# A change to a kernel

A Trainium2 kernel in raw Bass. Each change is traced through the code before it is run; then its result is given, and at the end why.

## The inputs

From the reference program:

~~~python
D_MODEL = 1024
BATCH = 1
SEQ = 256
DEPTH = 1
MEM_LEN = 256
NSA_HEAD_DIM = 64
NSA_WIDTH = D_MODEL // 2
NSA_HEADS = NSA_WIDTH // NSA_HEAD_DIM
NSA_KV_GROUPS = 2
NSA_Q_PER_KV = NSA_HEADS // NSA_KV_GROUPS
CMP_BLOCK = 32
CMP_STRIDE = 16
CMP_HIDDEN = 2 * NSA_HEAD_DIM
SLC_BLOCK = 64
SLC_TOPN = 16
SLC_QBLOCK = 64
WIN = 512
WIN_QBLOCK = 128
FORCE_SCORE = 1e4
HG_DK = 128
HG_DV = HG_DK
HG_HEADS = (D_MODEL - NSA_WIDTH) // HG_DK
HG_CHUNK = 64
XA_HEADS = 4
XA_HEAD_DIM = D_MODEL // XA_HEADS
PEER_HEADS = 8
PEER_NKEYS = 128
PEER_N_EXPERTS = PEER_NKEYS * PEER_NKEYS
PEER_DKEY = 128
PEER_TOPK = 16
PEER_TOKEN_BLOCK = 128
IN_SPLITS = (NSA_WIDTH,) + (NSA_KV_GROUPS * NSA_HEAD_DIM,) * 6 + (NSA_HEADS * 3,) + (HG_HEADS * HG_DK, HG_HEADS * HG_DK, HG_HEADS * HG_DV, HG_HEADS * HG_DV)
IN_COLS = sum(IN_SPLITS)
LN_EPS = 1e-5
NEG_INF = -1e30
DEEPNORM_ALPHA = (2.0 * DEPTH) ** 0.25
DEEPNORM_BETA = (8.0 * DEPTH) ** -0.25
_drawn_inputs = setup_inputs
def setup_inputs(seed: int = 0) -> dict:
    key = jax.random.key(seed)
    ks = jax.random.split(key, 18)
    def nrm(k, shape, scale):
        return jax.random.normal(k, shape, jnp.float32) * scale
    D = D_MODEL
    return {
        'x': nrm(ks[0], (BATCH, SEQ, D), 1.0),
        'mem': nrm(ks[1], (BATCH, MEM_LEN, D), 1.0),
        'w_in': nrm(ks[2], (DEPTH, D, IN_COLS), D ** -0.5),
        'cmp_pos': nrm(ks[3], (DEPTH, 2, CMP_BLOCK, NSA_HEAD_DIM), 0.1),
        'cmp_w1': nrm(ks[4], (DEPTH, 2, CMP_BLOCK * NSA_HEAD_DIM, CMP_HIDDEN), (CMP_BLOCK * NSA_HEAD_DIM) ** -0.5),
        'cmp_w2': nrm(ks[5], (DEPTH, 2, CMP_HIDDEN, NSA_HEAD_DIM), CMP_HIDDEN ** -0.5),
        'hgrn_lb_logits': nrm(ks[6], (DEPTH + 1, HG_HEADS, HG_DK), 0.5),
        'hgrn_norm_w': 1.0 + nrm(ks[7], (DEPTH, HG_HEADS, HG_DV), 0.02),
        'w_out': nrm(ks[8], (DEPTH, D, D), D ** -0.5 * DEEPNORM_BETA),
        'xa_wq': nrm(ks[9], (DEPTH, D, D), D ** -0.5),
        'xa_wkv': nrm(ks[10], (DEPTH, D, 2 * D), D ** -0.5),
        'xa_wo': nrm(ks[11], (DEPTH, D, D), D ** -0.5 * DEEPNORM_BETA),
        'peer_wq': nrm(ks[12], (DEPTH, D, PEER_HEADS * PEER_DKEY), D ** -0.5),
        'peer_subkeys': nrm(ks[13], (DEPTH, PEER_HEADS, 2, PEER_NKEYS, PEER_DKEY // 2), (PEER_DKEY // 2) ** -0.5),
        'peer_down': nrm(ks[14], (DEPTH, PEER_N_EXPERTS, D), D ** -0.5),
        'peer_up': nrm(ks[15], (DEPTH, PEER_N_EXPERTS, D), DEEPNORM_BETA),
        'ln_g': 1.0 + nrm(ks[16], (DEPTH, 3, D), 0.02),
        'ln_b': nrm(ks[17], (DEPTH, 3, D), 0.02),
    }
def setup_inputs(seed=0):
    import zlib
    import numpy as np
    out = dict(_drawn_inputs(seed))
    spreads = {}
    factors = {'hgrn_norm_w': 3.239}
    for name, (base, spread) in spreads.items():
        noise = np.random.default_rng([zlib.crc32(name.encode()), seed]).standard_normal(out[name].shape)
        drawn = base * np.exp(spread * noise) if base else spread * noise
        out[name] = jnp.asarray(drawn.astype(out[name].dtype))
    for name, factor in factors.items():
        out[name] = (out[name] * factor).astype(out[name].dtype)
    return out
~~~

## The kernel

This version passes the check below. Parts that the changes do not touch are left out, as marked.

~~~python
import numpy as np
import concourse.bass as bass
import concourse.mybir as mybir
FP32 = mybir.dt.float32
F32R = mybir.dt.float32r
BF16 = mybir.dt.bfloat16
F16 = mybir.dt.float16
U32 = mybir.dt.uint32
U16 = mybir.dt.uint16
ACT = mybir.ActivationFunctionType
ALU = mybir.AluOpType
AX = mybir.AxisListType
P = 128
D = 1024
S = 256
NT = S // P
KD = D // P
HD = 64
NH = 8
G = 2
REP = NH // G
CB, CS = 32, 16
NC = (S - CB) // CS + 1
HH = 4
XH = 4
PH = 8
TOPK = 16
NK = 128
E_TILES = NK * NK // P
ALPHA = 2.0 ** 0.25
EPS = 1e-5
VG = 2 * P + 3 * NH
RUNS = [("kc", "T", 0, 1), ("vc", "T", 0, 1), ("ks", "T", 0, 1), ("kw", "T", 0, 1), ("q", "T", 0, 4),
# ... lines 34 to 36 left out
OUTPUT_TILES = {"wo": [(0, 0), (0, 2), (1, 0), (0, 4), (0, 6), (1, 2), (1, 4), (1, 6)],
                "xo": [(0, 0), (1, 0), (0, 2), (0, 4), (0, 6), (1, 2), (1, 4), (1, 6)]}
JOINT, CROSS_JOINT = 3, 6
# ... lines 40 to 61 left out
TILES, AT, USES = plan()
N1 = len(TILES)
DEPTH = 4
EARLY = 8
FIRST, WARM = 2, 28
LAST = 8
RING = 5
GATE_SCALE = 2.0 ** 15
HALF = E_TILES // 2
TOK = 8
GROUPS = S // TOK
VECTOR_READS = ("wo", "xo")
def consumers():
    count, out = 0, []
    for name, kind, i, k0, m, cols, first, last, use in TILES:
        if first:
            if name in VECTOR_READS:
                for t in range(NT):
                    out.append((1, 2 * i + t + 1 if name == "wo" else 4 + i + 2 * t + 1))
                continue
            if name == "pq":
                for t in range(NT):
                    out.append((0, count + i + 2 * t + 1))
                continue
            for _ in range(1 if kind == "T" else NT):
                count += 1
                out.append((0, count))
    return out
TAKEN = consumers()
def banks():
    where = []
    for name, kind, i, k0, m, cols, first, last, use in TILES:
        if first:
            for t in range(1 if kind == "T" else NT):
                home = {("wo", 0): 2, ("wo", 1): 4, ("xo", 1): 4, ("pq", 1): 4}.get((name, i))
                where.append((use + t) % 2 if home is None else home + t)
    before = [max((v for v in range(u) if where[v] == where[u]), default=None) for u in range(len(where))]
    return where, before
BANK, BEFORE = banks()
FIRST_HALVES = [n for n, (name, *_, last, use) in enumerate(TILES) if name in VECTOR_READS and last]
UNITS = []
for pair in range(REP // 2):
    UNITS += [(b, pair, t) for b in range(2) for t in range(NT)] + [(2, pair, 0)]
XU = len(UNITS)
def order():
    out = []
    n = 0
    def gemm(k):
        nonlocal n
        for _ in range(k):
            out.append(("gemm", n))
            if AT["hf"] <= n < AT["hf"] + HH:
                out.append(("decay", n - AT["hf"]))
            n += 1
    def bare(k):
        nonlocal n
        for _ in range(k):
            out.append(("bare", n))
            if AT["hf"] <= n < AT["hf"] + HH:
                out.append(("decay", n - AT["hf"]))
            n += 1
    gemm(AT["vg"])
    out.append(("blocks", 0))
    gemm(AT["hq"] - n)
    out += [("hidden", 0), ("scores", 0)]
    gemm(1)
    out.append(("gelu", 0))
    gemm(1)
    last = XU - 1
    for u in range(last + 1):
        out.append(("weigh", u))
        if u < 2:
            gemm(1)
        else:
            out.append(("feed_lo", n - 1))
        bare(1)
        if u >= 2:
            out.append(("level", (u - 2, 0)))
        out.append(("turn_probs", u))
        if u < last:
            out.append(("scores", u + 1))
        if u == 0:
            out.append(("compressed", 0))
        out.append(("feed_lo", n - 1))
        if u in (6, 7):
            out.append(("silu", u - 6))
        bare(1)
        assert u != 1 or n == AT["hv"]
        if u == 0:
            out.append(("feed_lo", n - 1))
        if u >= 2:
            out.append(("level", (u - 2, 1)))
        out.append(("values", u))
        if UNITS[u][0] == 2:
            out.append(("gather", UNITS[u][1]))
    out.append(("feed_lo", n - 1))
    gemm(1)
    out += [("level", (8, 0)), ("read_out", 0)]
    gemm(1)
    out += [("read_out", 1), ("rms", 0), ("rms", 1)]
    gemm(AT["wo"] + 2 - n)
    out += [("turn", 0), ("turn", 1), ("turn_lo", 0), ("turn_lo", 1)]
    gemm(KD - JOINT - 2)
    joint = range(n, n + JOINT)
    n += JOINT
    out += [("joint", joint[0]), ("norm", (0, 0))] + [("feed", m) for m in joint] + [("feed_lo", m) for m in joint[:2]]
    late = range(n, n + 4)
    n += 4
    out += [("bare", late[0]), ("turn", 2), ("norm", (0, 1)), ("bare", late[1]), ("feed_lo", joint[2]), ("bare", late[2]),
            ("turn", 3), ("turn_lo", 2), ("feed_lo", late[0]), ("turn_lo", 3), ("bare", late[3])]
    out += [("feed_lo", m) for m in late[1:]]
    assert n == AT["xq"]
    gemm(AT["xq"] - n)
    for stage in range(XH + 2):
        first = n
        bare(1)
        if 0 <= stage - 1 < XH:
            out.append(("cross_weigh", stage - 1))
        bare(1 if stage < XH else 0)
        out += [("feed_lo", m) for m in range(first, n)]
        out += [(what, stage - lag) for lag, what in ((2, "cross_values"), (1, "cross_probs"), (0, "cross_scores"))
                if 0 <= stage - lag < XH]
    assert n == AT["pq"] - CROSS_JOINT
    joint = range(n, n + CROSS_JOINT)
    n += CROSS_JOINT
    out += [("part", (m, 0)) for m in joint]
    out += [("feed", m) for m in joint[:4]] + [("feed_lo", m) for m in joint[:4]] + [("norm", (1, 0))]
    out += [("part", (m, 1)) for m in joint[:4]] + [("feed", m) for m in joint[4:]]
    out += [("turn", 4), ("half", 1)] + [("feed_lo", m) for m in joint[4:]] + [("turn_lo", 4)]
    out += [("part", (m, 1)) for m in joint[4:]]
    query = range(n, n + KD)
    n += KD
    assert n == N1
    out += [("feed", query[0]), ("moments", (1, 1)), ("feed", query[1]), ("feed_lo", query[0]), ("scale", (1, 1, 0)),
            ("feed_lo", query[1]), ("scale", (1, 1, 1))]
    out += [("feed", m) for m in query[2:4]] + [("feed_lo", m) for m in query[2:4]]
    out += [("part", (m, 0)) for m in query[:6]] + [("query", (0, 0)), ("turn", 5), ("turn_lo", 5)]
    out += [("part", (m, 0)) for m in query[6:]] + [("query", (1, 0))]
    out += [("part", (m, 1)) for m in query[:4]] + [("query", (0, 1)), ("turn_query", (0, 0)), ("part", (query[4], 1)),
            ("turn_query", (0, 1)), ("feed", query[4]), ("part", (query[5], 1)), ("route", 0), ("feed", query[5]),
            ("part", (query[6], 1)), ("route", 1), ("part", (query[7], 1)), ("query", (1, 1)), ("turn_query", (1, 0)),
            ("feed", query[6]), ("feed", query[7]), ("route", 2)]
    return out
ORDER = order()
DOWN, UP = N1, N1 + E_TILES
ALL = N1 + 2 * E_TILES
POOL_FROM, POOL_TO = N1, N1 + 30
DECODE = 8
WIDE = [j for j in range(48, 121) if j < HALF or j > 100 and j % 3]
APART = 16
SD = S - APART
APART_GROUP = SD // TOK
APART_AT = [52 + 3 * k for k in range(APART)]
APART_END = 100
ROWS, X_ALL = 4, 3
ROWS_AT = E_TILES - 4 * (ROWS + X_ALL)
def slot(n):
    if n < N1:
        return n % EARLY
    if UP + E_TILES - LAST <= n < UP + E_TILES - LAST + EARLY - RING:
        return RING + n - (UP + E_TILES - LAST)
    return (n - N1 + N1 % EARLY - (EARLY - RING if n >= UP + E_TILES - LAST else 0)) % RING
def act_slot(j):
    return j % 4 + (4 if j >= E_TILES - 4 else 0)
def slots():
    held, count, before, arrived = {}, [0] * EARLY, [], []
    for n in range(ALL):
        q = slot(n)
        before.append(held.get(q))
        held[q] = n
        count[q] += 16 if n >= FIRST else 0
        arrived.append(count[q])
    return before, arrived
SLOT_BEFORE, ARRIVED = slots()
def hi_slot(n):
    q = (n - AT["xo"]) % (2 * DEPTH)
    if AT["xo"] <= n < N1 and q >= DEPTH:
        return q
    if UP + E_TILES - LAST <= n < UP + E_TILES - 4:
        return 2 * DEPTH + n % DEPTH
    return n % DEPTH
def hi_slots():
    held, before = {q: AT["xo"] - 1 for q in range(DEPTH, 2 * DEPTH)}, []
    for n in range(ALL):
        before.append(held.get(hi_slot(n)))
        held[hi_slot(n)] = n
    return before
HI_BEFORE = hi_slots()
def table_order():
    out = []
    g = 0
    for j in range(E_TILES):
        out.append(("down", j))
        if j == 0:
            out += [("turn_query", (1, 1)), ("route", 3)]
        elif j < 3:
            out += [("route", 2 * j + 2), ("route", 2 * j + 3)]
        if j == 30:
            out.append(("softmax", 0))
        if j >= 22 and j % 2 == 0 and (j - 22) // 2 < DECODE:
            out.append(("decode", (j - 22) // 2))
        if j == 44:
            out.append(("index", 0))
        if 0 < g <= GROUPS and out[-2] == ("gates", g - 1):
            out.append(("apply", g - 1))
        if g < GROUPS and j >= HALF + g * 15 // 8:
            out.append(("gates", g))
            g += 1
        if j == E_TILES - 3:
            out += [("act", 0), ("act", 1)]
    out += [("act", 2), ("act", 3)]
    for j in range(E_TILES):
        out.append(("up", j) if j < E_TILES - LAST else ("last", j))
        while g < 2 * GROUPS and j >= (g - GROUPS) * 39 // 20:
            out.append(("gates", g))
            g += 1
        if j + 4 < E_TILES - 4:
            out.append(("act", j + 4))
        if j == E_TILES - LAST:
            out += [("act", E_TILES - 4 + i) for i in range(4)] + [("late", E_TILES - 1)]
    assert g == 2 * GROUPS
    return out
TABLE_ORDER = table_order()
def late_tiles(j):
    first = E_TILES - LAST + 2 * (j + DEPTH - (E_TILES - LAST))
    return range(max(first, E_TILES - LAST), min(first + 2, E_TILES - 1))
class Steps:
    def __init__(self, engine, semaphore):
        self.engine, self.semaphore, self.count = engine, semaphore, 0
    def __call__(self, instruction):
        instruction.then_inc(self.semaphore, 1)
        self.count += 1
        return self.count
    def wait(self, count=None):
        self.engine.wait_ge(self.semaphore, self.count if count is None else count)
def build(nc, a):
    from contextlib import ExitStack
    ctx = ExitStack()
    with ctx:
        base = -(-nc.sbuf_base // 32) * 32
        place = {"at": base}
        def sb(name, shape, dt=FP32, at=None):
            size = int(np.prod(shape[1:])) * {FP32: 4, F32R: 4, BF16: 2, F16: 2, U32: 4}[dt]
            size = -(-size // 32) * 32
            where = place["at"] if at is None else at
            if at is None:
                place["at"] += size
            return nc.alloc_sbuf_tensor_at(name, shape, dt, offset=where)
        def ps(name, shape, dt=FP32):
            return ctx.enter_context(nc.psum_tensor(name, shape, dt))
        def sem(name):
            return ctx.enter_context(nc.semaphore(name))
        ident = sb("ident", [P, P])
        identb = sb("identb", [P, P], BF16)
        x2 = sb("x2", [P, NT, D])
        B_at = place["at"]
        b_two = sb("b_two", [P, 2, KD, S], F32R)
        b_hi, b_lo = b_two[:, 0], b_two[:, 1]
        hi = [sb(f"hi{i}", [P, D], F32R) for i in range(DEPTH)]
        raw, lo = [], []
        def raw_slot(i):
            at = place["at"]
            raw.append(sb(f"raw{i}", [P, D]))
            lo.append(sb(f"lo{i}", [P, D], F32R, at=at))
        for i in range(RING):
            raw_slot(i)
        R_at = place["at"]
        H = sb("H", [P, E_TILES, S])
        late_at = place["at"]
        route_s = sb("route_s", [P, PH * NT, 2 * NK], at=R_at + (E_TILES - 16) * S * 4)
        place["at"] = R_at + 80 * S * 4
        unit_w = sb("unit_w", [P, NT, 2, NK])
        unit_m = sb("unit_m", [P, NT, 2, TOPK])
        unit_c = sb("unit_c", [P, NT, TOPK, TOPK])
        unit_v = sb("unit_v", [P, NT, TOPK * TOPK])
        ranked_i = sb("ranked_i", [P, PH * NT, 2, TOPK], U32)
        ranked_f = sb("ranked_f", [P, PH * NT, 2, TOPK, 2], F16)
        picked_p = sb("picked_p", [P, PH * NT * TOPK], U32)
        picked_ab = sb("picked_ab", [P, 2, PH * NT * TOPK], U32)
        picked_f = sb("picked_f", [P, 2, PH * NT * TOPK], F16)
        picked_e = sb("picked_e", [P, 2, PH * NT, TOPK // 2, 2 * TOPK], F16)
        assert place["at"] <= R_at + (E_TILES - 16) * S * 4
        place["at"] = late_at
        chosen = sb("chosen", [P, 2, PH * NT, TOPK])
        chosen_s = sb("chosen_s", [P, PH * NT, TOPK])
        i1T = sb("i1T", [P, S], F16)
        i2T = sb("i2T", [P, S], F16)
        gT = sb("gT", [P, S])
        g_two = sb("g_two", [P, GROUPS, 2, TOK], F16)
        g_hi, g_lo = g_two[:, :, 0, :], g_two[:, :, 1, :]
        iota16 = sb("iota16", [P, TOPK, 2], F16)
# ... lines 353 to 357 left out
        one2 = [sb(f"one2_{i}", [P, TOK // 2, NK, 2], F16) for i in range(2)]
        same1 = sb("same1", [P, TOK // 2, HALF, 2], F16)
        one1 = [sb(f"one1_{i}", [P, 2, TOK // 2, HALF, 2], F16) for i in range(2)]
        one1_hi, one1_lo = ([one1[i][:, c] for i in range(2)] for c in range(2))
        act_at = place["at"]
        place["at"] += 1024
        one1_end = sb("one1_end", [P, TOK // 2, HALF, 2], BF16)
        expert = sb("expert", [P, APART], U32)
        dots = sb("dots", [P, APART])
        rest_g = sb("rest_g", [P, APART])
        apart_g = [sb(f"apart_g{i}", [P, APART], BF16) for i in range(3)]
        rows = [sb(f"rows{i}", [P, D], at=R_at + (ROWS_AT + 4 * i) * S * 4) for i in range(ROWS)]
        x_all = [sb(f"x_all{i}", [P, D], at=R_at + (ROWS_AT + 4 * (ROWS + i)) * S * 4) for i in range(X_ALL)]
        assert place["at"] <= nc.sbuf_usable_end, place["at"] - nc.sbuf_usable_end
        ln_last = sb("ln_last", [P, 2, D], at=B_at)
# ... lines 373 to 381 left out
        H_REUSED = (place["at"] - R_at) // (S * 4)
# ... lines 383 to 438 left out
        QF = sb("QF", [P, HH, S])
        KB = sb("KB", [P, HH, S])
# ... lines 441 to 507 left out
        apart_x, expert_ready, products, dots_done, apart_gelu = (
            sem("apart_x"), sem("expert_ready"), sem("products"), sem("dots_done"), sem("apart_gelu"))
        rows_in = [sem(f"rows_in{i}") for i in range(ROWS)]
        x_all_in = [sem(f"x_all_in{i}") for i in range(X_ALL)]
        dve_step, silu_ready = sem("dve_step"), sem("silu_ready")
        first_half, third_quarter = sem("first_half"), sem("third_quarter")
        block = ctx.enter_context(nc.Block())
        def unit(u):
            b, pair, t = UNITS[u]
            return b, pair, t, REP if b < 2 else G * NT * 2, P * (t + 1) if b < 2 else NC
        TURNED = (1, 2, 4, 6, 8, 10)
        def turned_out(i, b):
            return psG[i][:] if i < 2 else turned_bank(i)[:, b * 512:(b + 1) * 512]
        def turned_bank(i):
            return psT if i in (2, 5) else psO
        def pair_of(p):
            return (p_hi[:], p_lo[:]) if p == 0 else (o_hi[:, 2:4, :], o_lo[:, 2:4, :])
        def later_half(columns, L):
            return columns.rearrange("p (n b l) -> p n b l", b=2, l=L)[:, :, 1, :]
        def cross_half(h):
            return slice(h % 2 * 512, h % 2 * 512 + 512)
# ... lines 529 to 556 left out
        def _(pool):
# ... lines 558 to 586 left out
            pool.wait_ge(norm_ready, 2 * NT)
            pool.dma_start(a["apart"], x2[P - APART:P, NT - 1, :]).then_inc(apart_x, 16)
            pool.wait_ge(expert_ready, 1)
            pool.wait_ge(apart_x, 16)
            for k in range(APART):
                pool.wait_ge(tile_used, DOWN + APART_AT[k] - 6)
                if k >= ROWS:
                    pool.wait_ge(dots_done, k - ROWS + 1)
                pool.indirect_dma_start(rows[k % ROWS][:], None, a["down_rows"],
                                        bass.IndirectOffsetOnAxis(expert[:, k:k + 1], 0))\
                    .then_inc(rows_in[k % ROWS], 16)
                pool.wait_ge(tile_used, DOWN + APART_AT[k] - 5)
                if k >= X_ALL:
                    pool.wait_ge(products, k - X_ALL + 1)
                pool.dma_start(x_all[k % X_ALL][:], a["apart"][k:k + 1, :].broadcast_to([P, D]))\
                    .then_inc(x_all_in[k % X_ALL], 16)
            pool.wait_ge(h_out, E_TILES)
            for i, name in enumerate(("ln_g", "ln_b")):
                pool.dma_start(ln_last[:, i, :], a[name][2:3, :].broadcast_to([P, D])).then_inc(ln_in, 16)
        @block.scalar
        def _(act):
            def split(n):
                act.wait_ge(raw_in[slot(n)], ARRIVED[n])
                if n == UP + E_TILES - LAST:
                    act.wait_ge(act_lo, H_REUSED)
                if HI_BEFORE[n] is not None:
                    act.wait_ge(tile_used, HI_BEFORE[n] + 1)
                act.activation(hi[hi_slot(n)][:], raw[slot(n)][:], ACT.Copy).then_inc(hi_done, 1)
            def take(n):
                name, kind, i, k0, m, cols, first, last, use = TILES[n]
                if not last or name in VECTOR_READS:
                    return
                act.wait_ge(tile_used, n + 1)
# ... lines 620 to 657 left out
            def take_probsT(u):
                b, g, t, heads, keys = unit(u)
                act.wait_ge(turned, u + 1)
                if u:
                    act.wait_ge(pv_done, u)
                if b == 2:
                    act.activation(probsT[0:NC, 0:heads * P], psT[0:NC, 0:heads * P], ACT.Copy).then_inc(probsT_ready, 1)
                else:
                    w = heads * P * (keys // P)
                    act.activation(probsT[:, 0:w], psT[:, 0:w], ACT.Copy).then_inc(probsT_ready, 1)
            def take_query(i):
                half, t = i
                act.wait_ge(query_turned, half * NT + t + 1)
                act.activation(qryT[:, 4 * half:4 * half + 4, t * P:(t + 1) * P],
                               (psT, psS)[half][:, t * 512:(t + 1) * 512].rearrange("p (k c) -> p k c", c=P), ACT.Copy)\
                    .then_inc(query_ready, 1)
            def take_scores(h):
                for u in range(h * NT, (h + 1) * NT):
                    act.wait_ge(score_done, u + 1)
                    act.activation(route_s[:, u % NT * PH + h, :],
                                   (psO, psT)[u % 4 // 2][:, u % 2 * 512:u % 2 * 512 + S], ACT.Copy).then_inc(score_out, 1)
            def cross_exps(h):
                act.wait_ge(cross_max, h + 1)
                if h >= 2:
                    act.wait_ge(cross_turned, h - 1)
                else:
                    act.wait_ge(turned, XU)
                for t in range(NT):
                    at = h % 2 * 512 + t * S
                    last = act.activation(probs[:, at:at + S], psS[:, at:at + S], ACT.Exp,
                                          bias=neg_max[:, h % 2, t:t + 1], scale=(D // XH) ** -0.5,
                                          accum_out=row_sum[:, h % 2, t:t + 1])
                last.then_inc(cross_exp, 1)
            def cross_take(h):
                act.wait_ge(cross_turned, h + 1)
                if h >= 2:
                    act.wait_ge(cross_valued, h - 1)
                else:
                    act.wait_ge(pv_done, XU)
                act.activation(probsT[:, cross_half(h)], psT[:, 0:512], ACT.Copy).then_inc(cross_probsT, 1)
# ... lines 698 to 788 left out
            for what, j in TABLE_ORDER:
                if what == "down":
                    act.wait_ge(tile_used, DOWN + j + 1)
                    if j in WIDE:
                        act.activation(H[:, j, 0:SD], psG[j % 2][:, S:S + SD], ACT.Copy).then_inc(h_low, 1)
                    if j - 1 in WIDE:
                        act.wait_ge(h_sum, WIDE.index(j - 1) + 1)
                        act.activation(H[:, j - 1, 0:SD], H[:, j - 1, 0:SD], ACT.Gelu).then_inc(h_out, 1)
                    if j not in WIDE:
                        act.activation(H[:, j, 0:SD], psG[j % 2][:, 0:SD], ACT.Gelu).then_inc(h_out, 1)
                    split(DOWN + j + DEPTH)
                    if j - 1 in APART_AT:
                        k = APART_AT.index(j - 1)
                        act.wait_ge(products, k + 1)
                        act.activation(rows[k % ROWS][:], rows[k % ROWS][:], ACT.Copy, accum_out=dots[:, k:k + 1])\
                            .then_inc(dots_done, 1)
                    if j == APART_END:
                        act.wait_ge(dots_done, APART)
                        act.activation(dots[:], dots[:], ACT.Gelu).then_inc(apart_gelu, 1)
                elif what == "turn_query":
# ... lines 809 to 820 left out
                elif what == "act":
                    if j == 0:
                        act.wait_ge(gated, GROUPS)
                    if j == HALF:
                        act.wait_ge(gated, 2 * GROUPS)
                    if 4 <= j < E_TILES - 4:
                        act.wait_ge(tile_used, UP + j - 3)
# ... lines 828 to 839 left out
        def _(dve):
            step = Steps(dve, dve_step)
            def rest(n):
                if POOL_FROM <= n < POOL_TO or n >= ALL:
                    return
                dve.wait_ge(hi_done, n + 1)
                dve.tensor_tensor(lo[slot(n)][:], raw[slot(n)][:], hi[hi_slot(n)][:].bitcast(FP32), ALU.subtract)\
                    .then_inc(lo_done, 1)
# ... lines 848 to 865 left out
            def variance(t, st, m, eps=EPS):
                dve.bn_aggr(m[:, t, :], st[:, t, :, :].rearrange("p c s -> p (c s)")).then_inc(dve_step, 1)
                step.count += 1
                step.wait()
                dve.tensor_scalar(m[:, t, 1:2], m[:, t, 1:2], eps, None, ALU.add).then_inc(var_ready, 1)
            def normalize(w, t, z, m, sd, rs, gb, halves=range(2)):
                dve.wait_ge(ln_in, 32 * (w + 1))
                for h in halves:
                    half, ready = ((slice(0, D // 2), half_ready), (slice(D // 2, D), norm_ready))[h]
                    step(dve.scalar_tensor_tensor(out=z[:, half], in0=z[:, half], scalar=m[:, t, 0:1], in1=gb[:, 0, half],
                                                  op0=ALU.subtract, op1=ALU.mult))
                    if ready is half_ready:
                        dve.wait_ge(std_ready, 3 + w * NT + t)
                        step(dve.reciprocal(rs[:, t, 0:1], sd[:, t, 0:1]))
                    step.wait()
                    dve.scalar_tensor_tensor(out=z[:, half], in0=z[:, half], scalar=rs[:, t, 0:1], in1=gb[:, 1, half],
                                             op0=ALU.mult, op1=ALU.add).then_inc(ready, 1)
# ... lines 883 to 903 left out
            def cross_maxima(h):
                dve.wait_ge(cross_scored, h + 1)
                step(dve.tensor_reduce(row_max[:, 0:NT], psS[:, cross_half(h)].rearrange("p (t n) -> p t n", n=S),
                                       AX.X, ALU.max))
                step.wait()
                dve.tensor_scalar(neg_max[:, h % 2, 0:NT], row_max[:, 0:NT], -(D // XH) ** -0.5, None, ALU.mult)\
                    .then_inc(cross_max, 1)
            def cross_weigh(h):
                dve.wait_ge(cross_exp, h + 1)
                step(dve.reciprocal(coef[:, 0:NT], row_sum[:, h % 2, 0:NT]))
                step.wait()
                both = probs[:, cross_half(h)].rearrange("p (t n) -> p t n", n=S)
                dve.tensor_tensor(both, both, coef[:, 0:NT].unsqueeze(2).broadcast_to([P, NT, S]), ALU.mult)\
                    .then_inc(cross_weighed, 1)
# ... lines 918 to 942 left out
            def gather(p):
                dve.wait_ge(pair_hi, p + 1)
                high, low = pair_of(p)
                dve.tensor_tensor(low, psO[:, 0:512].rearrange("p (j n) -> p j n", n=S), high.bitcast(FP32), ALU.subtract)\
                    .then_inc(pair_lo, 1)
# ... lines 948 to 982 left out
            LOWEST = -3.0e38
# ... lines 984 to 1021 left out
            for what, i in ORDER:
# ... lines 1023 to 1090 left out
                                      b_hi[:, 2 * i:2 * i + 2, :].bitcast(FP32), ALU.subtract).then_inc(cross_lo, 1)
                elif what == "decay":
                    dve.wait_ge(act_took, TAKEN[TILES[AT["hf"] + i][8]][1])
                    f = Fa[:, i * S:(i + 1) * S]
                    step(dve.tensor_scalar(f, f, lb[:, 5, i:i + 1], lb[:, 7, i:i + 1], ALU.mult, ALU.add))
                    step.wait()
                    step(dve.tensor_scalar(KB[:, i, :], f, -1.0, 1.0, ALU.mult, ALU.add))
                    step.wait()
                    dve.tensor_tensor(QF[:, i, :], f, hq[:, i, :], ALU.mult).then_inc(decay_ready, 1)
                elif what == "level" and i[0] < 8:
                    j, t = i
                    dve.wait_ge(level_done, 2 * j + t + 1)
                    if j == 0:
                        dve.wait_ge(att_zero, 1)
                        dve.wait_ge(mask_in, 16)
                    else:
                        dve.wait_ge(level_merged, 2 * j + t - 1)
                    if j == 7:
                        dve.tensor_copy(att[0:64, :, t, 64:P], psM[0:64, :].rearrange("p (n t) -> p n t", t=P)[:, :, 64:P])\
                            .then_inc(level_merged, 1)
                    elif j == 0:
                        dve.copy_predicated(att[:, :, t, :],
                                            level_mask[:, j, :].bitcast(U16).unsqueeze(1).broadcast_to([P, HH, P]),
                                            psM.rearrange("p (n t) -> p n t", t=P)).then_inc(level_merged, 1)
                    else:
                        L = 1 << (j - 1)
                        dve.copy_predicated(
                            att[:, :, t, :].rearrange("p h (n b l) -> p h n b l", b=2, l=L)[:, :, :, 1, :],
                            later_half(level_mask[:, j, :].bitcast(U16), L).unsqueeze(1)
                            .broadcast_to([P, HH, 64 // L, L]),
                            psM.rearrange("p (h t) -> p h t", t=P)[:, :, 0:64].rearrange("p h (n l) -> p h n l", l=L))\
                            .then_inc(level_merged, 1)
                    if t == 1 and j >= 1:
                        L = 1 << (j - 1)
                        n = HH * S // (2 * L)
                        F, F2 = (Fa, Fb) if j % 2 else (Fb, Fa)
                        fe = F[:, 0:2 * n].rearrange("p (n b) -> p n b", b=2)
                        if j == 1:
                            dve.wait_ge(decay_ready, HH)
                        else:
                            dve.wait_ge(factors_ready, j - 1)
                        q2 = QF[:].rearrange("p h t -> p (h t)").rearrange("p (n b l) -> p n b l", b=2, l=L)[:, :, 1, :]
                        k2 = KB[:].rearrange("p h t -> p (h t)").rearrange("p (n b l) -> p n b l", b=2, l=L)[:, :, 0, :]
                        dve.tensor_tensor(q2, q2, fe[:, :, 0].unsqueeze(2).broadcast_to([P, n, L]), ALU.mult)
                        dve.tensor_tensor(k2, k2, fe[:, :, 1].unsqueeze(2).broadcast_to([P, n, L]), ALU.mult)
                        dve.tensor_tensor(F2[:, 0:n], fe[:, :, 0], fe[:, :, 1], ALU.mult).then_inc(factors_ready, 1)
                elif what == "rms":
                    dve.wait_ge(read_out_ready, i + 1)
                    o3 = oh[:, i, :].rearrange("p (h e) -> p h e", e=P)
                    t3 = probs[:, i * 512:(i + 1) * 512].rearrange("p (h e) -> p h e", e=P)
                    sd, rs = std[:, i, :], rstd[:, i, :]
                    step(dve.tensor_tensor(t3, o3, o3, ALU.mult))
                    step.wait()
                    step(dve.tensor_reduce(sd, t3, AX.X, ALU.add))
                    step.wait()
                    dve.tensor_scalar(sd, sd, 1.0 / P, EPS, ALU.mult, ALU.add).then_inc(var_ready, 1)
                    dve.wait_ge(silu_ready, NT)
                    step(dve.tensor_tensor(oh[:, i, :], oh[:, i, :], hg[:, i, :], ALU.mult))
                    dve.wait_ge(std_ready, i + 1)
                    step(dve.reciprocal(rs, sd))
                    step.wait()
                    dve.tensor_tensor(o3, o3, rs.unsqueeze(2).broadcast_to([P, HH, P]), ALU.mult).then_inc(rec_ready, 1)
                elif what == "turn_lo":
                    t = i % 2
                    dst, rounded = (o_lo, o_hi) if i < 4 else (b_lo, b_hi)
                    for b in range(2) if i >= 2 else (1,):
                        dve.wait_ge(turn_hi, TURNED[i] + (b - 1 if i >= 2 else 0))
                        dve.tensor_tensor(dst[:, 4 * b:4 * b + 4, t * P:(t + 1) * P],
                                          turned_out(i, b).rearrange("p (k c) -> p k c", c=P),
                                          rounded[:, 4 * b:4 * b + 4, t * P:(t + 1) * P].bitcast(FP32), ALU.subtract)\
                            .then_inc(turn_lo, 1)
                elif what == "half":
                    add_residual(FIRST_HALVES[2], (i,))
                elif what in ("norm", "moments"):
                    w, t = i
                    for n in FIRST_HALVES[2 * w:2 * w + 2]:
                        if n >= (AT["wo"] + KD, AT["pq"])[w] - (JOINT, CROSS_JOINT)[w] and (w, t, n) != (1, 1, FIRST_HALVES[2]):
                            add_residual(n, (t,))
                    step.wait()
                    variance(t, stats, mv)
                    if what == "norm":
                        normalize(w, t, (x1, x2)[w][:, t, :], mv, std, rstd, ln_gb)
                elif what == "scale":
                    w, t, half = i
                    normalize(w, t, (x1, x2)[w][:, t, :], mv, std, rstd, ln_gb, (half,))
            for h in range(3, PH):
                route(h)
            step.wait()
            step(dve.tensor_copy(gate_z[:], chosen_s[:, :, 0]))
            step(dve.tensor_scalar(picked_ab[:, 0, :], picked_p[:], 4, None, ALU.logical_shift_right))
            step(dve.tensor_scalar(picked_ab[:, 1, :], picked_p[:], 15, None, ALU.bitwise_and))
            step.wait()
            dve.tensor_tensor(chosen_s[:], chosen_s[:], gate_z[:].unsqueeze(2).broadcast_to([P, PH * NT, TOPK]),
                              ALU.subtract).then_inc(shifted, 1)
            step(dve.tensor_copy(ranked_f[:].rearrange("p u c a b -> p (u c a) b"),
                                 ranked_i[:].rearrange("p u c a -> p (u c a)").unsqueeze(2)
                                 .broadcast_to([P, PH * NT * 2 * TOPK, 2])))
            step(dve.tensor_copy(picked_f[:], picked_ab[:]))
            step.wait()
            def decode(i):
                c, first = i // 4, i // 2 % 2 * PH
                units = slice(first, first + PH)
                rows = PH * TOPK // 2
                e = picked_e[:, c, units].rearrange("p u k a -> p (u k) a")
                if i % 2 == 0:
                    step(dve.tensor_tensor(e.rearrange("p n (a b) -> p n a b", b=2),
                                           iota16[:].unsqueeze(1).broadcast_to([P, rows, TOPK, 2]),
                                           picked_f[:, c, first * TOPK:(first + PH) * TOPK]
                                           .rearrange("p (n b) -> p n b", b=2).unsqueeze(2)
                                           .broadcast_to([P, rows, TOPK, 2]), ALU.is_equal))
                    step.wait()
                    step(dve.tensor_tensor(picked_e[:, c, units], picked_e[:, c, units],
                                           ranked_f[:, units, c].rearrange("p u a b -> p u (a b)").unsqueeze(2)
                                           .broadcast_to([P, PH, TOPK // 2, 2 * TOPK]), ALU.mult))
                    return
                for half in (16, 8, 4):
                    step.wait()
                    step(dve.tensor_tensor(e[:, :, 0:half], e[:, :, 0:half], e[:, :, half:2 * half], ALU.add))
                step.wait()
                step(dve.tensor_tensor(chosen[:, c, units, :].rearrange("p u k -> p (u k)")
                                       .rearrange("p (n b) -> p n b", b=2), e[:, :, 0:2], e[:, :, 2:4], ALU.add))
            def gate_weights():
                dve.wait_ge(gate_exp, 1)
                step(dve.tensor_reduce(gate_z[:], chosen_s[:], AX.X, ALU.add))
                step.wait()
                step(dve.reciprocal(gate_z[:], gate_z[:]))
                step.wait()
                dve.tensor_tensor(chosen_s[:], chosen_s[:], gate_z[:].unsqueeze(2).broadcast_to([P, PH * NT, TOPK]),
                                  ALU.mult).then_inc(gate_ready, 1)
            def one_hot(g):
                half, t0, s = g // GROUPS, g % GROUPS * TOK, g % 2
                if g >= 2:
                    dve.wait_ge(gates_done, g - 1)
                if g >= 1:
                    dve.wait_ge(one_ready, g)
                if g == GROUPS:
                    dve.wait_ge(gates_done, g)
                def pairs(x, n, t0=t0):
                    return x[:, t0:t0 + TOK].rearrange("p (k b) -> p k b", b=2).unsqueeze(2)\
                        .broadcast_to([P, TOK // 2, n, 2])
                def columns(c0, n):
                    return iota[:, c0:c0 + n, :].unsqueeze(1).broadcast_to([P, TOK // 2, n, 2])
                if t0 >= SD:
                    def wide_range(x):
                        return x[:].bitcast(BF16)
                    same = wide_range(same1)
                    dve.tensor_tensor(wide_range(one2[s]), columns(0, NK), pairs(i2T, NK), ALU.is_equal)
                    step(dve.tensor_tensor(same, columns(half * HALF, HALF), pairs(i1T, HALF), ALU.is_equal))
                    step.wait()
                    dve.tensor_tensor(wide_range(one1_hi[s]), same, pairs(apart_g[0], HALF, t0 - SD), ALU.mult)
                    step(dve.tensor_tensor(wide_range(one1_lo[s]), same, pairs(apart_g[1], HALF, t0 - SD), ALU.mult))
                    step.wait()
                    dve.tensor_tensor(same if s else one1_end[:], same, pairs(apart_g[2], HALF, t0 - SD), ALU.mult)\
                        .then_inc(one_ready, 1)
                    return
                dve.tensor_tensor(one2[s][:], columns(0, NK), pairs(i2T, NK), ALU.is_equal)
                step(dve.tensor_tensor(same1[:], columns(half * HALF, HALF), pairs(i1T, HALF), ALU.is_equal))
                step.wait()
                dve.tensor_tensor(one1[s][:], same1[:].unsqueeze(1).broadcast_to([P, 2, TOK // 2, HALF, 2]),
                                  g_two[:, g % GROUPS].rearrange("p c (k b) -> p c k b", b=2).unsqueeze(3)
                                  .broadcast_to([P, 2, TOK // 2, HALF, 2]), ALU.mult).then_inc(one_ready, 1)
            def apply_gates(g):
                half, t0, s = g // GROUPS, g % GROUPS * TOK, g % 2
                if g % GROUPS == 0:
                    dve.wait_ge(h_out, (half + 1) * HALF)
                dve.wait_ge(gates_done, g + 1)
                h = H[:, half * HALF:(half + 1) * HALF, t0:t0 + TOK]
                if t0 >= SD:
                    dve.tensor_copy(h, psO[:, s * 512:(s + 1) * 512].rearrange("p (k j) -> p j k", k=TOK)).then_inc(gated, 1)
                    return
                dve.tensor_tensor(h, psO[:, s * 512:(s + 1) * 512].rearrange("p (k j) -> p j k", k=TOK), h, ALU.mult)\
                    .then_inc(gated, 1)
            def add_low(j):
                dve.wait_ge(h_low, WIDE.index(j) + 1)
                dve.tensor_tensor(H[:, j, 0:SD], psG[j % 2][:, 0:SD], H[:, j, 0:SD], ALU.add).then_inc(h_sum, 1)
            def product(k):
                dve.wait_ge(rows_in[k % ROWS], 16 * (k // ROWS + 1))
                dve.wait_ge(x_all_in[k % X_ALL], 16 * (k // X_ALL + 1))
                dve.tensor_tensor(rows[k % ROWS][:], rows[k % ROWS][:], x_all[k % X_ALL][:], ALU.mult).then_inc(products, 1)
            def apart_gates():
                dve.wait_ge(apart_gelu, 1)
                step(dve.tensor_tensor(rest_g[:], dots[:], gT[:, SD:S], ALU.mult))
                for i in range(3):
                    step.wait()
                    step(dve.tensor_copy(apart_g[i][:], rest_g[:]))
                    if i < 2:
                        step.wait()
                        step(dve.tensor_tensor(rest_g[:], rest_g[:], apart_g[i][:], ALU.subtract))
                step.wait()
            for what, j in TABLE_ORDER:
                if what == "down":
                    if j - 1 in WIDE:
                        add_low(j - 1)
                    rest(DOWN + j + 3)
                    if j in APART_AT:
                        product(APART_AT.index(j))
                    if j == APART_END:
                        apart_gates()
                elif what == "up":
                    if j + 3 < E_TILES - LAST:
                        rest(UP + j + 3)
                    if j + DEPTH >= E_TILES - LAST:
                        for late in late_tiles(j):
                            rest(UP + late)
                elif what == "late":
                    rest(UP + j)
                elif what == "decode":
                    decode(j)
                    if j == DECODE - 1:
                        gate_weights()
                elif what == "index":
                    dve.wait_ge(index_out, 4)
                    dve.scalar_tensor_tensor(out=expert[:], in0=i1T[:, SD:S], scalar=float(NK), in1=i2T[:, SD:S],
                                             op0=ALU.mult, op1=ALU.add).then_inc(expert_ready, 1)
                    step(dve.tensor_tensor(g_lo, gT[:].rearrange("p (g k) -> p g k", k=TOK), g_hi, ALU.subtract))
                    step.wait()
                    one_hot(0)
                elif what == "gates":
                    if j + 1 < 2 * GROUPS:
                        one_hot(j + 1)
                    if j >= GROUPS:
                        apply_gates(j)
                elif what == "apply":
                    apply_gates(j)
                elif what == "act":
                    dve.wait_ge(act_hi, j + 1)
                    dve.tensor_tensor(a_lo[act_slot(j)][:], H[:, j, :], a_hi[act_slot(j)][:].bitcast(FP32), ALU.subtract)\
                        .then_inc(act_lo, 1)
            for t in range(NT):
                if t == 0:
                    dve.wait_ge(first_half, len(FIRST_HALVES) + 1)
                for c in range(2):
                    if t == 1:
                        dve.wait_ge((third_quarter, tile_used)[c], (1, N1 + 2 * E_TILES - LAST + 1)[c])
                    z = x2[:, t, c * 512:(c + 1) * 512]
                    step(dve.scalar_tensor_tensor(out=z, in0=z, scalar=ALPHA * GATE_SCALE,
                                                  in1=(psS, psT)[t][:, c * 512:(c + 1) * 512],
                                                  op0=ALU.mult, op1=ALU.add))
                    step.wait()
                    step(dve.bn_stats(stats2[:, t, c, :], z))
                step.wait()
                variance(t, stats2, mv2, EPS * GATE_SCALE ** 2)
                normalize(2, t, x2[:, t, :], mv2, std2, rstd2, ln_last)
        @block.tensor
        def _(pe):
            def three(out, hi_l, lo_l, hi_r, lo_r, start, stop):
                pe.matmul(out, hi_l, hi_r, start=start, stop=False)
                pe.matmul(out, hi_l, lo_r, start=False, stop=False)
                return pe.matmul(out, lo_l, hi_r, start=False, stop=stop)
            def lo_wait(n):
                if POOL_FROM <= n < POOL_TO:
                    pe.wait_ge(lo_pool, n - POOL_FROM + 1)
                else:
                    pe.wait_ge(lo_done, n + 1 if n < POOL_FROM else n + 1 - (POOL_TO - POOL_FROM))
            def gemm(n):
                name, kind, i, k0, m, cols, first, last, use = TILES[n]
                act_hi_t, act_lo_t = (b_hi, b_lo) if name in ("mk", "mv", "xo", "pq") else (o_hi, o_lo)
                if n >= FIRST:
                    lo_wait(n)
                if name == "mk" and i == 0:
                    pe.wait_ge(split_lo, 5)
                turned_in = 0
                if name == "wo" and i == 0 and k0 < 4:
                    pe.wait_ge(pair_lo, k0 // 2 + 1)
                if name == "xq" and i == 0 or name == "wo" and (i, k0) == (0, 4):
                    turned_in = TURNED[2 * ("wo", "xq").index(name) + 1]
                if name == "xo" and i == 0:
                    pe.wait_ge(cross_lo, k0 // 2 + 1)
                if first:
                    for u in range(use, use + (1 if kind == "T" else NT)):
                        if BEFORE[u] is not None:
# ... lines 1362 to 1419 left out
            def turn_query(i):
                half, t = i
                pe.wait_ge(act_took, TAKEN[TILES[AT["pq"] + 4 * half][8] + t][1])
                pe.wait_ge(turn_lo, TURNED[5])
                for h in range(4):
                    mm = pe.transpose((psT, psS)[half][:, t * 512 + h * P:t * 512 + (h + 1) * P],
                                      q_tok[:, half * NT + t, h * P:(h + 1) * P], ident[:])
                mm.then_inc(query_turned, 1)
            def route(h):
                if h == 0:
                    pe.wait_ge(subk_in, 48)
                pe.wait_ge(query_ready, NT if h < 4 else 2 * NT)
                for u in range(h * NT, (h + 1) * NT):
                    if u >= 4:
                        pe.wait_ge(score_out, u - 3)
                    t = u % NT
                    pe.matmul((psO, psT)[u % 4 // 2][:, u % 2 * 512:u % 2 * 512 + S],
                              qryT[:, h, t * P:(t + 1) * P], subk[:, h, :], start=True, stop=True).then_inc(score_done, 1)
# ... lines 1438 to 1501 left out
            def cross_scores(h):
                pe.wait_ge(act_took, TAKEN[TILES[AT["xq"] + 2 * h + 1][8]][1])
                if h >= 2:
                    pe.wait_ge(cross_exp, h - 1)
                else:
                    pe.wait_ge(turn_lo, TURNED[3])
                for t in range(NT):
                    at = h % 2 * 512 + t * S
                    for kk in range(2):
                        mm = pe.matmul(psS[:, at:at + S], xq[:, 2 * h + kk, t * P:(t + 1) * P],
                                       xk[:, 2 * h + kk, :], start=kk == 0, stop=kk == 1)
                mm.then_inc(cross_scored, 1)
            def cross_probs(h):
                pe.wait_ge(cross_weighed, h + 1)
                if h:
                    pe.wait_ge(cross_probsT, h)
                for t in range(NT):
                    for kb in range(2):
                        mm = pe.transpose(psT[:, (t * 2 + kb) * P:(t * 2 + kb + 1) * P],
                                          probs[:, h % 2 * 512 + t * S + kb * P:h % 2 * 512 + t * S + (kb + 1) * P],
                                          ident[:])
                mm.then_inc(cross_turned, 1)
            def cross_values(h):
                pe.wait_ge(cross_probsT, h + 1)
                if h >= 2:
                    pe.wait_ge(cross_lo, h - 1)
                turned_probs = probsT[:, cross_half(h)].rearrange("p (t k n) -> p t k n", t=NT, k=2)
                for d in range(2):
                    at = h % 2 * 512 + d * S
                    for kb in range(2):
                        mm = pe.matmul(psO[:, at:at + S].rearrange("p (t n) -> p t n", t=NT),
                                       xv[:, kb, (2 * h + d) * P:(2 * h + d + 1) * P], turned_probs[:, :, kb, :],
                                       start=kb == 0, stop=kb == 1)
                mm.then_inc(cross_valued, 1)
# ... lines 1536 to 1538 left out
            for what, i in ORDER:
# ... lines 1540 to 1583 left out
                elif what == "level":
# ... lines 1585 to 1592 left out
                    for h in range(HH):
# ... lines 1594 to 1602 left out
                        else:
                            L = 1 << (j - 1)
# ... lines 1605 to 1645 left out
            def down(j):
                n = DOWN + j
                lo_wait(n)
                if j - 2 in WIDE:
                    pe.wait_ge(h_sum, WIDE.index(j - 2) + 1)
                elif j >= 2:
                    pe.wait_ge(h_out, j - 1)
                wh = hi[hi_slot(n)][:].rearrange("p (k c) -> p k c", c=P)
                wl = lo[slot(n)][:].rearrange("p (k c) -> p k c", c=P)
                for k in range(KD):
                    if j in WIDE:
                        pe.matmul(psG[j % 2][:].rearrange("p (b n) -> p b n", b=2)[:, :, 0:SD], wh[:, k, :],
                                  b_two[:, :, k, 0:SD], start=k == 0, stop=False)
# ... lines 1659 to 1664 left out
            def gates(g):
# ... lines 1666 to 1671 left out
                out = psO[:, s * 512:(s + 1) * 512].rearrange("p (k j) -> p k j", k=TOK)
                for k in range(TOK) if g % GROUPS >= APART_GROUP else ():
                    two = one2[s][:].bitcast(BF16)[:, k // 2, :, k % 2]
                    parts3 = (one1_hi[s][:].bitcast(BF16), one1_lo[s][:].bitcast(BF16), same1[:].bitcast(BF16) if s else one1_end[:])
                    for i in range(3):
                        mm = pe.matmul(out[:, k, :], two, parts3[i][:, k // 2, :, k % 2], start=i == 0, stop=i == 2)
                for k in range(TOK) if g % GROUPS < APART_GROUP else ():
                    pe.matmul(out[:, k, :], one2[s][:, k // 2, :, k % 2], one1_hi[s][:, k // 2, :, k % 2], start=True, stop=False)
                    mm = pe.matmul(out[:, k, :], one2[s][:, k // 2, :, k % 2], one1_lo[s][:, k // 2, :, k % 2], start=False, stop=True)
# ... lines 1681 to 1732 left out
def tile_of(w):
    return w.reshape(KD, P, P).transpose(1, 0, 2).reshape(P, D)
# ... lines 1735 to 1767 left out
def kernel(x, mem, w_in, cmp_pos, cmp_w1, cmp_w2, hgrn_lb_logits, hgrn_norm_w, w_out,
# ... lines 1769 to 1796 left out
    aps = {k: nc.dram_tensor(f"in_{k}", v.shape, mybir.dt.from_np(v.dtype), kind="ExternalInput").ap()
           for k, v in arrays.items()}
    aps["apart"] = nc.dram_tensor("apart_x", (APART, D), FP32, kind="Internal").ap()
    aps["out"] = nc.dram_tensor("out_x", (S, D), FP32, kind="ExternalOutput").ap()
# ... lines 1801 to 1804 left out
~~~

## The check

Each version is built for the chip and then run in the instruction-level simulator with its race detector on. The run must end, and the outputs must be finite and agree with the reference within bounds. A version can fail by a data race, a semaphore race, a deadlock, NaN or inf, wrong values, a read of memory that it has not written, or a refusal by the build. The simulator fills memory that was never written with NaN and refuses most reads of bytes that still belong to an earlier tile. The race detector takes semaphore waits and drains, with what follows from them, as order. Queue order serves between TensorE's matmuls and transposes, except in the row-tile case below; on another engine it does not order a compute instruction's write after an earlier compute instruction's read, whatever the distance. It also counts as data races, when nothing orders them, two engines on one PSUM bank and 32-partition quadrant, reads included; two matmuls from different row tiles of one tiling mode into one bank and quadrant; and two Pool instructions in which different Q7 cores both read or both write the same 16 partitions, the cores being counted from each operand's start partition. A wait on an engine's compute instruction covers its earlier compute instructions. Most reads of SBUF or PSUM bytes last written under another tensor's name are refused, padding included.

## Change 1, to the kernel above

~~~diff
--- before.py
+++ after.py
@@ -207,13 +207,13 @@
 ALL = N1 + 2 * E_TILES
 POOL_FROM, POOL_TO = N1, N1 + 30
 DECODE = 8
-WIDE = [j for j in range(48, 121) if j < HALF or j > 100 and j % 3]
-APART = 16
+WIDE = [j for j in range(48, HALF)]
+APART = 24
 SD = S - APART
 APART_GROUP = SD // TOK
-APART_AT = [52 + 3 * k for k in range(APART)]
-APART_END = 100
-ROWS, X_ALL = 4, 3
+APART_AT = [50 + 13 * k // 5 for k in range(APART)]
+APART_END = 113
+ROWS, X_ALL = 2, 2
 ROWS_AT = E_TILES - 4 * (ROWS + X_ALL)
 def slot(n):
     if n < N1:
~~~

### Trace

1. Hunk, in order.
- `WIDE` becomes 48..63. It indexes `h_low`, `h_sum` and the `psG` layout.
- `APART` 16→24 gives `SD` = 232 and `APART_GROUP` = 29. It resizes `expert`, `dots`, `rest_g`, `apart_g` and DRAM `apart_x`.
- `APART_AT` = 50 + 13k//5 and `APART_END` = 113 move the products and gates.
- `ROWS, X_ALL` = 2, 2 puts `ROWS_AT` at 112 and resizes the `rows_in`/`x_all_in` rings.

2. `WIDE`: both sides count by `WIDE.index(j)`. First trip j=48: Activation increments `h_low` to 1, and `add_low(48)` at DVE j=49 waits for 1. Last trip j=63: count 16, `h_sum` 16. Tile 64 takes the branch `if j not in WIDE`, writing `H[:, 64, 0:232]` directly. The moving operand spans 2×232 = 464 columns, under 512. Counts agree.

3. Aliasing. `rows0` covers H tiles 112..115, `rows1` 116..119, `x_all` 120..127. `APART_AT` runs 50, 52, 55, 57, 60, 63, ..., 107, 109. The last product is at DVE j=109 and the last dot at Activation j=110; H tile 112 is first written by Activation at j=112. That write is issued after the dot, whose wait on `products` 24 covers the DVE reads; the last dot on `rows0`, at j=108, is covered by Activation's `tile_used` wait at j=112, since PE's `down(112)` waits for `h_out` 111. Earlier holder `route_s` starts at tile 112 too; Pool waits `expert_ready`, a DVE increment after all routing reads. Closed.

4. Can the two-slot ring block? k=2 needs `dots_done` ≥ 1 (Activation j=51) and `products` ≥ 1 (DVE j=50), while product(2) is at j=55. k=12 (j=81) needs `dots_done` 11, given at j=77. k=23 (j=109) needs `dots_done` 22, given at j=105. `rest(DOWN + j + 3)` comes before `product`, so PE stays fed. `rows_in` reaches 16*(k//2+1), one transfer in flight per slot. No cycle.

5. Are the apart gates in time? `apart_gates()` is at DVE j=113, after the gelu at Activation j=113. `one_hot(29)`, the first with t0=232 ≥ SD, is issued at `("gates", 28)`: 64 + 28*15//8 = 116. Its slice of `apart_g` is 0:8, and group 31 reads 16:24 of 24. In range and after the writes.

6. Operands: `x2[104:128]` is a DMA source, so partition 104 is no engine start problem. `expert[:, k:k+1]` is written for all 24 columns. Space: three fp32/U32 tiles go from 64 to 96 bytes and three BF16 ones from 32 to 64, 192 bytes in all; the total cannot be formed from the printed lines.

7. Which buffer holds the third gate part? `dve.tensor_tensor(same if s else one1_end[:], ...)`: odd groups keep it in `same1`, even groups in `one1_end`. PE reads it by `same1[:].bitcast(BF16) if s else one1_end[:]`. Formerly the apart groups were 30 (s=0) and 31 (s=1). Now they are 29 (s=1), 30 (s=0), 31 (s=1).

8. Who protects `same1` after an odd apart group? For group 31 the next is 32, and `if g == GROUPS: dve.wait_ge(gates_done, g)` waits for 32, covering gates(31). For group 29 the next is 30: the waits are `gates_done` ≥ 29, covering gates 0..28 only, and `one_ready` ≥ 30, a DVE increment. Then `tensor_tensor(same, columns(...), pairs(i1T, HALF), ALU.is_equal)` writes `same1`. Gates(29) on PE reads `same1` for k=0..7 with i=2, and may start once `one_ready` is 30.

9. Does another DVE wait cover gates(29)? `one_hot(30)` is at `("gates", 29)`, j = 64 + 54 = 118. Before it DVE meets apply 28 (`gates_done` 29) and `rest(DOWN+121)` (`hi_done`). The latter leads back through Activation's `tile_used` waits on tiles already finished, all before gates(29). Apply 29, with `gates_done` 30, comes after. Part of PE's `gates` is left out, but a wait on PE cannot hold DVE back unless DVE waits on its result, and none is printed. Nothing orders the write after the read.

10. Middle and last trips: group 30 keeps its part in `one1_end`, which `one_hot(31)` does not write. Group 61 followed by 62 repeats the fault in the second half; 63 has no successor. Normal groups do not let PE read `same1`.

11. Weighing: rings, aliasing and counts hold. The DVE write of `same1` in `one_hot(30)` against PE's gates(29) read is unordered on every schedule. Wrong gate values could follow, but the race is met first. The forecast is a data race on SBUF `same1`.

Verdict before the run: it fails with a data race (chance of passing: 4 in 100).

### Result

The version failed with a data race.

~~~text
RaceCondition: Single-core race (core 0)
WRITE(same1_91) without proper synchronization with prior op READ(same1_91) which is PE instruction #4918, but this WRITE is only synchronized with PE instructions through #4891.
Prior Instruction I-11111 :  PE Matmult out=[dt.float32@psO_set+512:[[1024, 128], [1, 64]]] in=[dt.bfloat16@same1_91_set:[[512, 128], [2, 64]], dt.bfloat16@one2_1_90_set:[[1024, 128], [2, 128]]] start_tensor_calc=False stop_tensor_calc=True tile_size=(128, 128) tile_position=(0, 0) 
Current Instruction I-4716 : DVE TensorTensor out=[dt.bfloat16@same1_91_set:[[512, 128], [1, 512]]] in=[dt.float16@iota_88_set:[[256, 128], [0, 4], [1, 128]], dt.float16@i1T_81_set+240:[[256, 128], [2, 4], [0, 64], [1, 2]]] op=AluOpType.is_equal  update:S[dve_step]++1
~~~

## Trying a fix

Step 8 found this fault: the DVE WRITE I-4716 is the `is_equal` into `same1` in `one_hot(30)`. The READ is PE #4918, a third-part matmul of gates(29), while DVE is synchronized only through #4891. A `gates_done` wait is needed there, and for group 62.

~~~diff
--- before.py
+++ after.py
@@ -1224,5 +1224,5 @@
                 if g >= 1:
                     dve.wait_ge(one_ready, g)
-                if g == GROUPS:
+                if g == GROUPS or g % 2 == 0 and g % GROUPS > APART_GROUP:
                     dve.wait_ge(gates_done, g)
                 def pairs(x, n, t0=t0):
~~~

The condition now also holds for groups 30 and 62, so DVE waits for `gates_done` 30 and 62 before writing `same1`. PE needs `one_ready` 30 or 62 for those, already given by one_hot(29) and one_hot(61), and apply 28 and 60 come earlier, so a deadlock is unlikely. No space is added. The risk left is a later fault, in the second half or in values, that the race hid. Chance of passing: 88 in 100.

The patched version passed the check.

The run confirms that the added wait orders the reported pair and that the check meets no later fault; the patched version was not run on a chip. The patch cures the fault. Because the wait stands before the `one2[s]` write too, it gives up that write's overlap with gates(29) and gates(61), though only `same1` needs it. The second-half wait was not tested alone.

## Why change 1 failed

A wait for a count covers only the work that the count includes and what is ordered before that work. `dve.wait_ge(gates_done, g - 1)` leaves out the group just before, and `one_ready` is DVE's own increment. In the passing kernel the only odd apart group with a successor is 31, and `if g == GROUPS` protects it. On a chip the engines run independently, and the Trainium skill's architecture page calls unsynced concurrent access a real hazard. Gates could come out wrong if DVE gets ahead (not run).

The trace in hindsight. The forecast was right. Step 8 decided it, with step 7 supplying the new parity. Step 9 shut the indirect routes: apply 28 waits for 29, and `rest(DOWN+121)` leads only to tiles finished before gates(29). Step 9 touched the left-out lines of `gates`; the message settles that they gave no order. The patched version passing also clears the ring, aliasing and space questions of steps 3 to 6 as far as the check goes. The repeat at groups 61 and 62 in step 10 was not reported separately; the added condition covers it too.

To carry over. When a change moves the first index of a special case whose buffer depends on parity, list each reader of a single-copy buffer and check that some wait before the next write, directly or through a chain, covers that reader, as for `same1` between groups 29 and 30.
